# A change to a kernel

A Trainium2 kernel in Tile for eight cores. Each change is traced through the code before it is run; then its result is given, and at the end why.

## The inputs

From the reference program:

~~~python
D_MODEL = 1024
BATCH = 1
SEQ = 1024
DEPTH = 1
N_HEADS_ATTN = 8
HEAD_DIM = 64
D_ATTN = N_HEADS_ATTN * HEAD_DIM
Q_BLOCK = 128
D_SSM = D_MODEL // 2
SSM_GROUP = 16
N_SSM_GROUPS = D_SSM // SSM_GROUP
SSM_STATE = 64
DT_MIN = 1e-3
DT_MAX = 1e-1
N_EXPERT_GROUPS = 4
EXPERTS_PER_GROUP = 8
N_EXPERTS = N_EXPERT_GROUPS * EXPERTS_PER_GROUP
TOP_K = 2
D_EXPERT = D_MODEL // 4
D_IN_PROJ = 3 * D_ATTN + N_HEADS_ATTN + D_SSM + 2 * D_MODEL
EPS = 1e-6
NEG_INF = -1e30
kernel_name = "hybrid_fox_s5_hier_moe_block"
~~~

## The kernel

This version passes the check below. Parts that the changes do not touch are left out, as marked.

~~~python
import concourse.bass as bass
import concourse.tile as tile
from concourse import mybir
BF = mybir.dt.bfloat16
F16 = mybir.dt.float16
F32 = mybir.dt.float32
I32 = mybir.dt.int32
OP = mybir.AluOpType
AF = mybir.ActivationFunctionType
AX = mybir.AxisListType
CORES = ("core_a", "core_b", "hbm")
GROUPS = [list(range(8))]
# ... lines 13 to 31 left out
def bc(ap, axis, n):
    u = ap.unsqueeze(axis)
    shape = list(u.shape)
    shape[axis] = n
    return u.to_broadcast(shape)
def kernel(tc, ins, outs):
    nc = tc.nc
    V, A, G, PE, SY = nc.vector, nc.scalar, nc.gpsimd, nc.tensor, nc.sync
    out = outs[0]
    pid = SY.partition_id()
    from contextlib import ExitStack
    es = ExitStack()
    with es:
        ET = mybir.EngineType
        es.enter_context(tc.manual_schedule(engines={ET.PE, ET.Activation, ET.DVE, ET.SP, ET.Pool}))
        P = es.enter_context(tc.tile_pool(name="persist", bufs=1))
# ... lines 48 to 51 left out
        def sb(pool, shape, dt, name, tag=None):
            return pool.tile(shape, dt, name=name, tag=tag) if tag else pool.tile(shape, dt, name=name)
        def pt(shape, dt=F32, name="pt"):
            return ps_t.tile(shape, dt, tag="t", name=name)
        def pm(shape=(128, 512), name="pm"):
            return ps_m.tile(list(shape), F32, tag="m", name=name)
        def pa(shape=(128, 2, 512), name="pa"):
            return ps_a.tile(list(shape), F32, tag="a", name=name)
        def rsq_ops(o, x, shape, name):
            t = sb(pA, shape, F32, name + "t")
            y = sb(pA, shape, F32, name + "y")
            ops = [
                lambda: V.tensor_scalar(out=t[:].bitcast(I32), in0=x.bitcast(I32), scalar1=1, scalar2=None, op0=OP.logical_shift_right),
                lambda: V.tensor_scalar(out=y[:].bitcast(I32), in0=t[:].bitcast(I32), scalar1=-1.0, scalar2=float(0x5F3759DF), op0=OP.mult, op1=OP.add),
            ]
            for it in range(2):
                ops += [
                    lambda: V.tensor_tensor(out=t[:], in0=y[:], in1=y[:], op=OP.mult),
                    lambda: V.scalar_tensor_tensor(out=t[:], in0=t[:], scalar=0.5, in1=x, op0=OP.mult, op1=OP.mult),
                    lambda it=it: V.scalar_tensor_tensor(out=o if it else y[:], in0=t[:], scalar=1.5, in1=y[:], op0=OP.subtract, op1=OP.mult),
# ... lines 72 to 83 left out
        pA = pA_cm.__enter__()
        ssa = sb(P, [128, 8, 1], F32, "ssa")
        Tg = sb(P, [128, 8, 2, 128], F16, "Tg")
        ys = sb(P, [128, 8, 64], F16, "ys")
        ya = sb(P, [128, 8, 64], F16, "ya")
        class Link:
# ... lines 90 to 95 left out
                self.n += 1
                inc = self.c.remote_dma_broadcast_einops(dst[:], src[:], remote_sem=sem, **kw)
                self.c.wait_inc(sem, inc, acquire=[dst[:]])
# ... lines 99 to 105 stand in the diff
        wur = sb(pA, [128, 8, 64], BF, "wur")
        wvr = sb(pA, [128, 8, 320], BF, "wvr", "wvr")
        xown = sb(pA, [128, 1024], BF, "xown", "xown")
        xo = sb(P, [128, 1024], BF, "xo")
        gm = sb(P, [128, 8], BF, "gm")
        are = sb(pA, [128, 4], BF, "are")
# ... lines 112 to 114 left out
        B2 = sb(pA, [128, 4, 16], BF, "B2")
        Cs = sb(pA, [64, 128], BF, "Cs")
        dbc = sb(pA, [128, 4, 16], BF, "dbc")
# ... lines 118 to 124 stand in the diff
        for h in range(2):
            s = slice(64 * h, 64 * h + 64)
            A.dma_start(out=aim[s, :], in_=ins["ssm_A_im"].rearrange("o g n -> n (o g)"))
            A.dma_start(out=are[s, :], in_=ins["ssm_A_re"].rearrange("o g n -> n (o g)"))
        for a in range(2):
# ... lines 130 to 139 stand in the diff
        for a in range(2):
            SY.dma_start(out=wvr[:, :, 128 * a:128 + 128 * a], in_=w_in[:, :, bass.ds(pid * 128 + 2056 + 1024 * a, 128)])
        SY.dma_start(out=wvr[:, :, 256:320], in_=w_in[:, :, bass.ds(pid * 64 + 1024, 64)])
        wglu = sb(P, [128, 4, 512], BF, "wglu")
        SY.dma_start(out=wglu[:], in_=ins["w_glu"].rearrange("o (k p) n -> p (o k) n", p=128))
        wpa = sb(P, [128, 4, 1024], BF, "wpa")
        SY.dma_start(out=wpa[:], in_=ins["w_proj_attn"].rearrange("o (k p) n -> p (o k) n", p=128))
        wps = sb(P, [128, 4, 1024], BF, "wps")
        SY.dma_start(out=wps[:], in_=ins["w_proj_ssm"].rearrange("o (k p) n -> p (o k) n", p=128))
        wout = sb(P, [128, 8, 1024], BF, "wout")
        SY.dma_start(out=wout[:], in_=ins["w_out"].rearrange("o (k p) n -> p (o k) n", p=128))
        SY.dma_start(out=xo[:], in_=ins["x"].rearrange("o t d -> (o t) d")[bass.ds(pid * 128, 128), :])
        gfT = sb(P, [128, 8], BF, "gfT")
        SY.dma_start(out=gfT[:], in_=ins["norm_ffn_g"].rearrange("o (k p) -> p (o k)", p=128))
        gfb = sb(P, [128, 1024], BF, "gfb")
        SY.dma_start(out=gfb[:], in_=ins["norm_ffn_g"][0].partition_broadcast(128))
        wr = sb(P, [128, 8, 36], BF, "wr")
        SY.dma_start(out=wr[:, :, 0:4], in_=ins["w_router_group"].rearrange("o (k p) n -> p (o k) n", p=128))
        SY.dma_start(out=wr[:, :, 4:36], in_=ins["w_router_expert"].rearrange("o (k p) n -> p (o k) n", p=128))
        br = sb(P, [128, 36], BF, "br")
        SY.dma_start(out=br[:, 0:4], in_=ins["b_router_group"][0].partition_broadcast(128))
        SY.dma_start(out=br[:, 4:36], in_=ins["b_router_expert"][0].partition_broadcast(128))
        wg = sb(P, [128, 4, 8, 256], BF, "wg")
        wu = sb(P, [128, 4, 8, 256], BF, "wu")
        for e in range(4):
            for t, nm in ((wg, "w_expert_gate"), (wu, "w_expert_up")):
                SY.dma_start(
# ... lines 167 to 169 left out
        idf = sb(P, [128, 128], F32, "idf")
        G.memset(idf[:], 0.0)
        G.affine_select(out=idf[:], in_=idf[:], compare_op=OP.not_equal, fill=1.0, base=0, pattern=[[-1, 128]], channel_multiplier=1)
        idb = sb(P, [128, 128], BF, "idb")
        idh = sb(P, [128, 128], F16, "idh")
        G.tensor_copy(out=idb[:], in_=idf[:])
        io17 = sb(P, [128, 17], F32, "io17")
# ... lines 177 to 180 left out
        G.dma_start(out=Cs[:, 0:64], in_=ins["ssm_C_re"].rearrange("o g c n -> (o g c) n"))
        G.dma_start(out=Cs[:, 64:128], in_=ins["ssm_C_im"].rearrange("o g c n -> (o g c) n"))
        for t, (a, b) in ((B2, ("ssm_B_im", "ssm_B_re")), (B1, ("ssm_B_re", "ssm_B_im"))):
# ... lines 184 to 206 stand in the diff
        A.activation(out=dt_[:], in_=ldt[:], func=AF.Exp)
        whi = sb(pA, [128, 8, 193], F16, "whi", "whi")
        wlo = sb(pA, [128, 8, 129], F16, "wlo", "wlo")
        wfs = sb(pA, [128, 8], F32, "wfs")
        wvg = sb(pA, [128, 8, 320], F16, "wvg")
        xT = sb(P, [128, 8, 1024], BF, "xT", "xTw")
        xTs = xT[:].rearrange("p k (c j) -> p k c j", j=8)
        zu = sb(pA, [128, 8, 64], F32, "zu")
        sq = sb(pA, [128, 8, 128], F32, "sq", "sq")
        ssqk = sb(pA, [128, 8, 2], F32, "ssqk")
        fl = sb(pA, [128, 8], F32, "fl")
        zph = {}
# ... lines 219 to 225 stand in the diff
                A.copy(out=xTs[:, :, :, j], in_=tp[:])
        def zslot(j):
            if j < 4:
                return 0, j
            return j // 2 - 1, j % 2
        def zhi(j):
            g, m = zslot(j)
            if m == 0:
                zph[g] = pa((128, 4, 256), "zp") if g < 2 else pm((128, 2, 256), "zp2")
# ... lines 235 to 240 left out
        def zmm(j):
            zhi(j)
            zlo(j)
# ... lines 244 to 247 left out
        def zuc(g):
            a, b = GR[g]
            A.copy(out=zu[:, a:b, :], in_=zph[g][:, 0:b - a, 129:193])
        def zred(g):
            a, b = GR[g]
            V.tensor_reduce(out=ssqk[:, a:b, :], in_=sq[:, a:b, :].rearrange("p j (a d) -> p j a d", a=2), axis=AX.X, op=OP.add)
        xtile(0, V)
        for k in range(4):
            A.mul(whi[:, k, 0:128], wqk[:, k].rearrange("p a n -> p (a n)"), gmf[:, k:k + 1])
        for k in range(4, 8):
            V.tensor_scalar(out=whi[:, k, 0:128], in0=wqk[:, k].rearrange("p a n -> p (a n)"), scalar1=gmf[:, k:k + 1], scalar2=None, op0=OP.mult)
        G.tensor_tensor(out=whi[:, :, 129:193], in0=wur[:], in1=bc(gm[:], 2, 64), op=OP.mult)
        V.tensor_tensor(out=wfs[:], in0=wf[:, :, 0], in1=gmf[:], op=OP.mult)
        V.tensor_copy(out=whi[:, :, 128], in_=wfs[:])
        for k in range(8):
            V.scalar_tensor_tensor(out=wlo[:, k, 0:128], in0=wqk[:, k].rearrange("p a n -> p (a n)"), scalar=gmf[:, k:k + 1], in1=whi[:, k, 0:128], op0=OP.mult, op1=OP.subtract)
            if k == 0:
                V.tensor_tensor(out=wlo[:, :, 128], in0=wfs[:], in1=whi[:, :, 128], op=OP.subtract)
        zhi(0)
        xtile(1, A)
        junk = sb(pA, [128, 1024], BF, "junk", "junk")
        ssn = sb(pA, [128, 1], F32, "ssn")
        A.activation(out=junk[:], in_=xown[:], func=AF.Square, accum_out=ssn[:])
        link.send(ssa, ssn, repeat="R p f -> S p R f")
        ard = sb(pA, [128, 4], F32, "ard")
        V.tensor_tensor(out=ard[:], in0=are[:], in1=dt_[:], op=OP.mult)
        trn = sb(pA, [128, 4], F32, "trn")
        V.scalar_tensor_tensor(out=trn[:], in0=aim[:], scalar=1.0 / TWO_PI, in1=dt_[:], op0=OP.mult, op1=OP.mult)
        pw = sb(pA, [128, 4, 17], F32, "pw")
        V.tensor_tensor(out=pw[:], in0=bc(ard[:], 2, 17), in1=bc(io17[:], 1, 4), op=OP.mult)
        ph = sb(pA, [128, 4, 17], F32, "ph")
        V.tensor_tensor(out=ph[:], in0=bc(trn[:], 2, 17), in1=bc(io17[:], 1, 4), op=OP.mult)
        f8 = sb(pA, [128, 4], F32, "f8")
        f8r = sb(pA, [128, 4], F32, "f8r")
        V.tensor_scalar(out=f8[:], in0=trn[:], scalar1=8.0, scalar2=None, op0=OP.mult)
        mag = sb(pA, [128, 4, 17], F32, "mag")
        A.activation(out=mag[:], in_=pw[:], func=AF.Exp)
        def trig_args(src, n, name):
            r = sb(pA, [128, 4, n], F32, name + "r", name + "rs")
            q = sb(pA, [128, 4, n], F32, name + "q")
            a = sb(pA, [128, 4, n], F32, name + "a")
            return (r, q, a), [
                lambda: V.tensor_scalar(out=q[:], in0=src, scalar1=MAGIC, scalar2=-MAGIC, op0=OP.add, op1=OP.add),
                lambda: V.tensor_tensor(out=r[:], in0=src, in1=q[:], op=OP.subtract),
                lambda: V.scalar_tensor_tensor(out=a[:], in0=r[:], scalar=-1.0, in1=r[:], op0=OP.mult, op1=OP.min),
            ]
        def trig_act(r, q, a):
            A.activation(out=q[:], in_=r[:], func=AF.Sin, scale=TWO_PI * 0.9999999)
            A.activation(out=a[:], in_=a[:], func=AF.Sin, scale=TWO_PI, bias=hpi[:])
            return q, a
        tg, tg_ops = trig_args(ph[:], 17, "tg")
        weave([
            lambda: V.tensor_scalar(out=f8r[:], in0=f8[:], scalar1=MAGIC, scalar2=-MAGIC, op0=OP.add, op1=OP.add),
            lambda: V.tensor_tensor(out=f8[:], in0=f8[:], in1=f8r[:], op=OP.subtract),
        ], tg_ops)
        io128 = sb(P, [128, 128], F32, "io128")
        G.iota(io128[:], pattern=[[1, 128]], base=1, channel_multiplier=0, allow_small_or_imprecise_dtypes=True)
        ph2 = sb(pA, [128, 4, 128], F32, "ph2", "ph2")
        G.tensor_tensor(out=ph2[:], in0=bc(f8[:], 2, 128), in1=bc(io128[:], 1, 4), op=OP.mult)
        sn, cs = trig_act(*tg)
        zlo(0)
        xtile(2, V)
        tw, tw_ops = trig_args(ph2[:], 128, "tw")
        zmm(1)
        xtile(3, A)
        den = sb(pA, [128, 4], F32, "den")
        t4 = sb(pA, [128, 4], F32, "t4")
        weave(tw_ops, [
            lambda: V.tensor_tensor(out=den[:], in0=are[:], in1=are[:], op=OP.mult),
            lambda: V.tensor_tensor(out=t4[:], in0=aim[:], in1=aim[:], op=OP.mult),
            lambda: V.tensor_tensor(out=den[:], in0=den[:], in1=t4[:], op=OP.add),
            lambda: V.reciprocal(out=den[:], in_=den[:]),
        ])
        SIN, COS = trig_act(*tw)
        A.preload_act_table_set("natural_log_exp_and_others")
        A.mul(B2[0:64], B2[0:64], -1.0)
        Pr = sb(pA, [128, 4, 17], F32, "Pr")
        Pi = sb(pA, [128, 4, 17], F32, "Pi")
        G.tensor_tensor(out=Pr[:], in0=mag[:], in1=cs[:], op=OP.mult)
        G.tensor_tensor(out=Pi[:], in0=mag[:], in1=sn[:], op=OP.mult)
# ... lines 328 to 333 left out
        G.tensor_scalar(out=a1[:], in0=Pr[:, :, 1], scalar1=-1.0, scalar2=None, op0=OP.add)
        G.tensor_tensor(out=t5[:], in0=Pi[:, :, 1], in1=aim[:], op=OP.mult)
        G.tensor_tensor(out=t6[:], in0=Pi[:, :, 1], in1=are[:], op=OP.mult)
        G.tensor_tensor(out=t4[:], in0=a1[:], in1=are[:], op=OP.mult)
        G.tensor_tensor(out=t7[:], in0=a1[:], in1=aim[:], op=OP.mult)
        G.tensor_tensor(out=t4[:], in0=t4[:], in1=t5[:], op=OP.add)
        G.tensor_tensor(out=t6[:], in0=t6[:], in1=t7[:], op=OP.subtract)
        G.tensor_tensor(out=wre[:], in0=t4[:], in1=den[:], op=OP.mult)
        G.tensor_tensor(out=wim[:], in0=t6[:], in1=den[:], op=OP.mult)
# ... lines 343 to 346 left out
        wreb, wimb = bc(wre[:], 2, 8), bc(wim[:], 2, 8)
        G.tensor_tensor(out=Er[:], in0=Pr[:, :, 9:17], in1=wreb, op=OP.mult)
        G.tensor_tensor(out=e1[:], in0=Pi[:, :, 9:17], in1=wimb, op=OP.mult)
        G.tensor_tensor(out=Ei[:], in0=Pr[:, :, 9:17], in1=wimb, op=OP.mult)
        G.tensor_tensor(out=e2_[:], in0=Pi[:, :, 9:17], in1=wreb, op=OP.mult)
        G.tensor_tensor(out=Er[:], in0=Er[:], in1=e1[:], op=OP.subtract)
        G.tensor_tensor(out=Ei[:], in0=Ei[:], in1=e2_[:], op=OP.add)
        def cplx(o, r, i, x1, x2, op, n, name):
            ta = sb(pA, [128, 4, n, 16], F32, name, "cxa")
            tb = sb(pA, [128, 4, n, 16], F32, name + "b", "cxb")
            G.tensor_tensor(out=ta[:], in0=bc(r, 3, 16), in1=bc(x1, 2, n), op=OP.mult)
            G.tensor_tensor(out=tb[:], in0=bc(i, 3, 16), in1=bc(x2, 2, n), op=OP.mult)
            G.tensor_tensor(
                out=o.rearrange("p g n c -> p g (n c)"),
                in0=ta[:].rearrange("p g n c -> p g (n c)"),
                in1=tb[:].rearrange("p g n c -> p g (n c)"), op=op)
        tri = sb(P, [128, 128], F32, "tri")
        G.memset(tri[:], 1.0)
        G.affine_select(out=tri[:], in_=tri[:], compare_op=OP.is_gt, fill=0.0, base=0, pattern=[[1, 128]], channel_multiplier=-1)
        G.tensor_copy(out=idh[:], in_=idf[:])
        Bpow = sb(pA, [128, 4, 8, 16], F16, "Bpow")
        cplx(Bpow[:], Er[:], Ei[:], B1[:], B2[:], OP.add, 8, "bt")
        Bsh = sb(pA, [128, 4, 240], F16, "Bsh")
        G.memset(Bsh[:], 0.0)
        G.tensor_copy(out=Bsh[:, :, 112:128], in_=Bpow[:, :, 7, :])
        zmm(2)
        xtile(4, V)
        zmm(3)
        xtile(5, A)
# ... lines 376 to 378 left out
        A.copy(out=Cn[:, 0, 0:64], in_=Cs[:, 0:64])
        A.mul(Cn[:, 0, 64:128], Cs[:, 64:128], -1.0)
        A.mul(Cn[:, 1, 0:64], Cs[:, 64:128], -1.0)
        A.mul(Cn[:, 1, 64:128], Cs[:, 0:64], -1.0)
        sel = sb(pA, [128, 8], F32, "sel")
        sel16 = sb(pA, [128, 16], F32, "sel16")
        V.tensor_reduce(out=sel[:], in_=idf[:].rearrange("p (b a) -> p b a", a=16), axis=AX.X, op=OP.add)
        V.tensor_reduce(out=sel16[:], in_=idf[:].rearrange("p (b a) -> p a b", a=16), axis=AX.X, op=OP.add)
        bff = sb(pA, [128, 1], F32, "bff")
        V.tensor_copy(out=bff[:], in_=bf_[:])
        gqk = sb(pA, [128, 64], F32, "gqk")
        V.scalar_tensor_tensor(out=gqk[:], in0=gq[:], scalar=0.125, in1=gk[:], op0=OP.mult, op1=OP.mult)
        msx = sb(pA, [128, 8], F32, "msx")
        emsx = sb(pA, [128, 8], F32, "emsx")
        rstd = sb(pA, [128, 8], F32, "rstd")
        qk = sb(pA, [128, 8, 2, 64], F32, "qk")
        rqk = sb(pA, [128, 8, 2], F32, "rqk")
        def nat(ap):
            return ap.rearrange("p (c j) -> p j c", j=8)
        def qk_stat(a, b):
            hs = slice(a, b)
            return [lambda: V.scalar_tensor_tensor(out=ssqk[:, hs], in0=ssqk[:, hs], scalar=1.0 / 64, in1=bc(emsx[:, hs], 2, 2), op0=OP.mult, op1=OP.add)] + rsq_ops(rqk[:, hs, :], ssqk[:, hs, :], [128, b - a, 2], "rq%d" % a)
        def qk_apply(a, b, gs):
            hs = slice(a, b)
            def kpart(g):
                c, d = GR[g]
                V.tensor_tensor(out=qk[:, c:d, 1], in0=zph[g][:, 0:d - c, 64:128], in1=bc(rqk[:, c:d, 1], 2, 64), op=OP.mult)
                if d == b:
                    A.copy(out=Tk[:, hs, 64:128], in_=qk[:, hs, 1])
            def qpart(g, j):
                V.scalar_tensor_tensor(out=qk[:, j, 0], in0=zph[g][:, j - GR[g][0], 0:64], scalar=rqk[:, j, 0:1], in1=gqk[:], op0=OP.mult, op1=OP.mult)
                if j == b - 1:
                    A.copy(out=Tq[:, hs, 0:64], in_=qk[:, hs, 0])
            return [lambda g=g: kpart(g) for g in gs] + [lambda g=g, j=j: qpart(g, j) for g in gs for j in range(*GR[g])] + [
                lambda: V.tensor_tensor(out=Tk[:, hs, 0:64], in0=qk[:, hs, 1], in1=Tk[:, hs, 64:128], op=OP.subtract),
                lambda: V.tensor_tensor(out=Tq[:, hs, 64:128], in0=qk[:, hs, 0], in1=Tq[:, hs, 0:64], op=OP.subtract),
            ]
        def qk_ka(h, name):
            ka = pt([64, 4, 128], F16, name)
            for j in range(4):
                PE.transpose(ka[:, j, :], Tk[:, 4 * h + j, 64:128], idh[:])
            return ka
        def qk_tqk(h, name):
            t = pm((128, 512), name)[:].bitcast(F16).rearrange("p (a j n) -> p a j n", a=2, j=4)
            for a, src in ((0, Tq), (1, Tk)):
                for j in range(4):
                    PE.transpose(t[:, a, j, :], src[:, 4 * h + j, :], idh[:])
            return t[:, 0], t[:, 1]
# ... lines 427 to 449 stand in the diff
        weave(qk_stat(0, 4), [
            lambda: V.tensor_tensor(out=fl[:, 0:4], in0=zph[0][:, :, 128], in1=rstd[:, 0:4], op=OP.mult),
        ] + [lambda k=k: V.tensor_scalar(out=wvg[:, k, :], in0=wvr[:, k, :], scalar1=gmf[:, k:k + 1], scalar2=None, op0=OP.mult) for k in range(5, 8)])
# ... lines 453 to 455 left out
        V.tensor_copy(out=rtok[:], in_=rtp[:])
        zred(1)
        zmm(6)
# ... lines 459 to 473 stand in the diff
        mkk = sb(P, [128, 128], BF, "mkk")
        G.memset(mkk[:], 0.0)
# ... lines 476 to 495 stand in the diff
        V.scalar_tensor_tensor(out=fa[:], in0=fl[:], scalar=-1.0, in1=fl[:], op0=OP.mult, op1=OP.min)
# ... lines 497 to 512 stand in the diff
        tq0, tk0 = qk_tqk(0, "tqk0")
# ... lines 514 to 519 stand in the diff
        cr = sb(pA, [128, 8], F32, "cr")
        weave(qk_stat(4, 8), [
            lambda: V.tensor_scalar(out=fl[:], in0=fl[:], scalar1=0.0, scalar2=None, op0=OP.min),
            lambda: V.tensor_tensor(out=fa[:], in0=fa[:], in1=fl[:], op=OP.subtract),
            lambda: V.tensor_tensor_scan(out=cc[:], data0=one8[:], data1=fa[:], initial=0.0, op0=OP.mult, op1=OP.add),
        ])
        PE.matmul(cpx[:, 0:1], tri[:], cc[:, 7:8], start=True, stop=True)
        up = pt([128, 4, 128], F16, "up")
        for g in range(4):
            PE.transpose(up[:, g, :], uP[:, g].rearrange("p j c -> p (j c)"), idh[:])
# ... lines 530 to 536 stand in the diff
            lambda: V.tensor_copy(out=Tc[:, :, 64], in_=cc[:]),
            lambda: V.tensor_tensor(out=cr[:], in0=cc[:], in1=Tc[:, :, 64], op=OP.subtract),
# ... lines 539 to 552 stand in the diff
        tq1, tk1 = qk_tqk(1, "tqk1")
        in2p = pm((128, 4, 128), "in2p")
# ... lines 555 to 638 stand in the diff
        mtp = pt((128, 4, 128), F32, "mtp")
        for g in range(4):
            for j in range(8):
# ... lines 642 to 701 stand in the diff
        iocap = sb(P, [128, CAP], F16, "iocap")
        G.iota(iocap[:], pattern=[[1, CAP]], base=0, channel_multiplier=0, allow_small_or_imprecise_dtypes=True)
        hold = DR.tile([1, 64], F16, name="hold")
        SY.dma_start(out=hold[:], in_=ya[0:1, 0, :])
        wd = sb(P, [128, 4, 2, 1024], BF, "wd", "xTw")
        for e in range(4):
            SY.dma_start(
# ... lines 709 to 712 left out
        wrf = sb(P, [128, 8, 36], F32, "wrf")
        wrc = sb(P, [128, 8, 72], F16, "wrc")
        G.tensor_tensor(out=wrf[:], in0=wr[:], in1=bc(gfT[:], 2, 36), op=OP.mult)
        G.tensor_copy(out=wrc[:, :, 0:36], in_=wrf[:])
        G.tensor_tensor(out=wrc[:, :, 36:72], in0=wrf[:], in1=wrc[:, :, 0:36], op=OP.subtract)
# ... lines 718 to 724 stand in the diff
            for r in range(8):
                PE.transpose(tgp[:, r, :], Tg[:, r, a, :], idh[:])
            A.copy(out=Tgc[:, a], in_=tgp)
        mixS = sb(pA, [128, 8, 128], F16, "mixS", "junk")
        mixA = sb(pA, [128, 8, 128], F16, "mixA", "wlo")
        yaT = sb(pA, [128, 4, 128], F16, "yaT", "wqk")
        yaf = ya[:].rearrange("p r c -> p (r c)")
        pps = pa((128, 8, 128), "pps")
# ... lines 733 to 743 stand in the diff
            for c in range(4):
                for k in range(4):
                    PE.matmul(ppa[:, c, :], wpa[:, k, (4 * h + c) * 128:(4 * h + c + 1) * 128], yaT[:, k, :], start=(k == 0), stop=(k == 3))
            V.scalar_tensor_tensor(out=mixA[:, hs], in0=Tgc[:, 0, hs], scalar=1.0, in1=ppa[:], op0=OP.add, op1=OP.mult)
            V.tensor_tensor(out=mixA[:, hs], in0=mixA[:, hs], in1=mixS[:, hs], op=OP.add)
        xop = [pt((128, 512), F32, "xop%d" % h) for h in range(2)]
# ... lines 750 to 755 left out
        pA = pC
# ... lines 757 to 764 left out
        XH = sb(pC, [128, 8, 128], F16, "XH", "mixS")
# ... lines 766 to 768 left out
        xnp = [pm((128, 4, 128), "xnp%d" % h) for h in range(2)]
        r2 = sb(pC, [128, 1], F32, "r2")
        r2s = sb(pC, [128, 1], F32, "r2s")
        for h in range(2):
            cs_ = slice(h * 512, (h + 1) * 512)
            V.scalar_tensor_tensor(out=x2[:, cs_], in0=xop[h][:], scalar=0.5, in1=xo[:, cs_], op0=OP.mult, op1=OP.add)
            for k in range(4):
                PE.transpose(xnp[h][:, k, :], x2[:, (4 * h + k) * 128:(4 * h + k + 1) * 128], idf[:])
            A.activation(out=jk2, in_=x2[:, cs_], func=AF.Square, accum_out=ss2[:, h:h + 1])
            A.copy(out=XH[:, 4 * h:4 * h + 4], in_=xnp[h][:])
        G.tensor_tensor(out=xnf, in0=x2[:], in1=gfb[:], op=OP.mult)
        V.tensor_tensor(out=XL[:, 0:4], in0=xnp[0][:], in1=XH[:, 0:4], op=OP.subtract)
        V.tensor_tensor(out=r2s[:], in0=ss2[:, 0:1], in1=ss2[:, 1:2], op=OP.add)
        V.tensor_scalar(out=r2s[:], in0=r2s[:], scalar1=1.0 / 1024, scalar2=EPS, op0=OP.mult, op1=OP.add)
        weave(rsq_ops(r2[:], r2s[:], [128, 1], "r2"), [
            lambda: V.tensor_tensor(out=XL[:, 4:8], in0=xnp[1][:], in1=XH[:, 4:8], op=OP.subtract)])
        rp = pt((128, 72), F32, "rp")
# ... lines 786 to 788 left out
        A.mul(xn16[:], xnf, r2[:])
        L = sb(pC, [128, 36], F32, "L")
        L1 = sb(pC, [128, 36], F32, "L1")
        V.scalar_tensor_tensor(out=L1[:], in0=rp[:, 36:72], scalar=r2[:], in1=br[:], op0=OP.mult, op1=OP.add)
        V.scalar_tensor_tensor(out=L[:], in0=rp[:, 0:36], scalar=r2[:], in1=L1[:], op0=OP.mult, op1=OP.add)
        gmx = sb(pC, [128, 1], F32, "gmx")
        V.tensor_reduce(out=gmx[:], in_=L[:, 0:4], axis=AX.X, op=OP.max)
        gn = sb(pC, [128, 4], F32, "gn")
        gn2 = sb(pC, [128, 4], F32, "gn2")
        V.tensor_scalar(out=gn[:], in0=L[:, 0:4], scalar1=gmx[:], scalar2=None, op0=OP.subtract)
        ge = sb(pC, [128, 4], F32, "ge")
        gsum = sb(pC, [128, 1], F32, "gsum")
        A.activation(out=ge[:], in_=gn[:], func=AF.Exp, accum_out=gsum[:])
        V.tensor_scalar(out=gn2[:], in0=gn[:], scalar1=0.0, scalar2=-1e30, op0=OP.not_equal, op1=OP.mult)
        Em = sb(pC, [128, 32], F32, "Em")
        V.tensor_tensor(out=Em[:].rearrange("p (g e) -> p g e", g=4), in0=L[:, 4:36].rearrange("p (g e) -> p g e", g=4), in1=bc(gn2[:], 2, 8), op=OP.add)
        m8 = sb(pC, [128, 8], F32, "m8")
        V.max(out=m8[:], in_=Em[:])
        M = sb(pC, [128, 32], F16, "M")
        V.tensor_scalar(out=M[:], in0=Em[:], scalar1=m8[:, 1:2], scalar2=None, op0=OP.is_ge)
        nm1 = sb(pC, [128, 1], F32, "nm1")
        V.tensor_scalar(out=nm1[:], in0=m8[:, 0:1], scalar1=-1.0, scalar2=None, op0=OP.mult)
        pp = pt((128, 32), F32, "pp")
# ... lines 812 to 814 left out
        V.tensor_scalar(out=pos[:], in0=M[:], scalar1=-1000.0, scalar2=1000.0, op0=OP.mult, op1=OP.add)
        V.tensor_tensor(out=posm[:], in0=pp[:], in1=pos[:], op=OP.add)
        Pm = sb(pC, [128, 32, CAP], F16, "Pm")
        for h in range(2):
            hs = slice(16 * h, 16 * h + 16)
            V.tensor_tensor(out=Pm[:, hs], in0=bc(posm[:, hs], 2, CAP), in1=bc(iocap[:], 1, 16), op=OP.is_equal)
        Ex = sb(pC, [128, 32], F32, "Ex")
        A.activation(out=Ex[:], in_=Em[:], func=AF.Exp, bias=nm1[:])
        e2 = sb(pC, [128, 1], F32, "e2")
        A.activation(out=e2[:], in_=m8[:, 1:2], func=AF.Exp, bias=nm1[:])
        XD = [sb(pC, [128, 8, 4, NS], F16, "XD%d" % i) for i in range(2)]
        Pf = Pm[:].rearrange("p e s -> p (e s)")
        for k in range(8):
            o = XD[k // 4][:, :, k % 4, :].rearrange("p (h c) s -> p h c s", h=2)
            for h in range(2):
                dp = (pm((128, NSL // 2), "dp") if h == 0 else pt((128, NSL // 2), F32, "dp"))
# ... lines 831 to 834 left out
                else:
                    A.copy(out=o[:, 1], in_=i_)
# ... lines 837 to 839 left out
        V.tensor_scalar(out=e2[:], in0=e2[:], scalar1=1.0, scalar2=gsum[:], op0=OP.add, op1=OP.mult)
        V.reciprocal(out=e2[:], in_=e2[:])
        V.tensor_scalar(out=e2[:], in0=e2[:], scalar1=0.5, scalar2=None, op0=OP.mult)
        Wh = sb(pC, [128, 32], F16, "Wh")
        V.scalar_tensor_tensor(out=Wh[:], in0=Ex[:], scalar=e2[:], in1=M[:], op0=OP.mult, op1=OP.mult)
# ... lines 845 to 883 left out
        V.tensor_tensor(out=PW[:], in0=Pm[:], in1=bc(Wh[:], 2, CAP), op=OP.mult)
# ... lines 885 to 888 left out
        A.copy(out=QT[:], in_=qtp[:])
# ... lines 890 to 911 left out
~~~

## The check

Each version is built for the chip and then run in the instruction-level simulator with its race detector on. The run must end, and the outputs must be finite and agree with the reference within bounds. A version can fail by a data race, a semaphore race, a deadlock, NaN or inf, wrong values, a read of memory that it has not written, or a refusal by the build. The simulator fills memory that was never written with NaN and refuses most reads of bytes that still belong to an earlier tile. Tile gives a tile its slot at its first write; tiles of one tag take their slots in the order in which the code first writes them, while other ready work may be reordered; a deadlock over slots is found when the kernel is built. The race detector takes semaphore waits and drains, with what follows from them, as order. Queue order serves between TensorE's matmuls and transposes, except in the row-tile case below; on another engine it does not order a compute instruction's write after an earlier compute instruction's read, whatever the distance. It also counts as data races, when nothing orders them, two engines on one PSUM bank and 32-partition quadrant, reads included; two matmuls from different row tiles of one tiling mode into one bank and quadrant; and two Pool instructions in which different Q7 cores both read or both write the same 16 partitions, the cores being counted from each operand's start partition. A wait on an engine's compute instruction covers its earlier compute instructions. Most reads of SBUF or PSUM bytes last written under another tensor's name are refused, padding included.

## Change 1, to the kernel above

~~~diff
--- before.py
+++ after.py
@@ -99,7 +99,7 @@
             def close(self):
                 self.cm.__exit__(None, None, None)
         link = Link([ssa, Tg, ys, ya])
-        xs = sb(pA, [128, 8, 1024], BF, "xs", "big")
+        xs = [sb(pA, [128, 2, 1024], BF, "xs%d" % i, "xs%d" % i) for i in range(4)]
         xr = ins["x"].rearrange("o (p j) d -> p (o j) d", j=8)
         wqk = sb(pA, [128, 8, 2, 64], BF, "wqk", "wqk")
         wf = sb(pA, [128, 8, 1], BF, "wf")
@@ -118,7 +118,7 @@
         gq = sb(pA, [128, 64], BF, "gq")
         gk = sb(pA, [128, 64], BF, "gk")
         bf_ = sb(pA, [128, 1], BF, "bfg")
-        SY.dma_start(out=xs[:, 0, :], in_=xr[:, 0, :])
+        SY.dma_start(out=xs[0][:, 0, :], in_=xr[:, 0, :])
         A.dma_start(out=gm[:], in_=ins["norm_mix_g"].rearrange("o (k p) -> p (o k)", p=128))
         A.dma_start(out=ldt[:], in_=ins["ssm_log_dt"][0].partition_broadcast(128))
         A.preload_act_table_set("natural_log_exp_and_others")
@@ -130,10 +130,10 @@
             SY.dma_start(out=wqk[:, :, a, :], in_=w_in[:, :, bass.ds(pid * 64 + 512 * a, 64)])
         SY.dma_start(out=wur[:], in_=w_in[:, :, bass.ds(pid * 64 + 1544, 64)])
         SY.dma_start(out=wf[:], in_=w_in[:, :, bass.ds(pid + 1536, 1)])
-        SY.dma_start(out=xs[:, 1, :], in_=xr[:, 1, :])
+        SY.dma_start(out=xs[0][:, 1, :], in_=xr[:, 1, :])
         SY.dma_start(out=xown[:], in_=xr[:, bass.ds(pid, 1), :].rearrange("p j d -> p (j d)"))
         for j in range(2, 8, 2):
-            SY.dma_start(out=xs[:, j:j + 2, :], in_=xr[:, j:j + 2, :])
+            SY.dma_start(out=xs[j // 2][:], in_=xr[:, j:j + 2, :])
         SY.dma_start(out=gq[:], in_=ins["q_norm_g"][0].partition_broadcast(128))
         SY.dma_start(out=gk[:], in_=ins["k_norm_g"][0].partition_broadcast(128))
         SY.dma_start(out=bf_[:], in_=ins["b_forget"][0].partition_broadcast(128))
@@ -184,23 +184,18 @@
             G.dma_start(out=t[0:64], in_=ins[a].rearrange("o g n c -> n (o g) c"))
             G.dma_start(out=t[64:128], in_=ins[b].rearrange("o g n c -> n (o g) c"))
         G.dma_start(out=dbc[:].rearrange("p g c -> p (g c)"), in_=ins["ssm_D"][0].partition_broadcast(128))
-        qA = sb(pA, [69, 1024], F16, "qA")
-        kA = sb(pA, [69, 1024], F16, "kA")
+        qA = sb(pA, [67, 1024], F16, "qA")
+        kA = sb(pA, [67, 1024], F16, "kA")
         qB = sb(pA, [128, 1024], F16, "qB")
         kB = sb(pA, [128, 1024], F16, "kB")
-        Tm = sb(pA, [128, 8, 69], F16, "Tm")
         Tq = sb(pA, [128, 8, 128], F16, "Tq")
         Tk = sb(pA, [128, 8, 128], F16, "Tk")
-        Tc = sb(pA, [128, 8, 69], F16, "Tc")
+        Tc = sb(pA, [128, 8, 67], F16, "Tc")
         one8 = sb(pA, [128, 8], F32, "one8")
-        VG = sb(pA, [128, 8, 321], F16, "VG")
+        Vt = sb(pA, [128, 8, 64], F16, "Vt")
         V.memset(one8[:], 1.0)
-        V.memset(qA[64:69, :], 16.0)
-        V.memset(Tm[:], 0.0)
-        V.memset(Tm[:, :, 64:67], 16.0)
+        V.memset(qA[64:67, :], 16.0)
         V.memset(Tc[:], 0.0)
-        V.memset(Tc[:, :, 67:69], 16.0)
-        V.memset(VG[:, :, 320:321], 1.0)
         gmf = sb(pA, [128, 8], F32, "gmf")
         dt_ = sb(pA, [128, 4], F32, "dt_")
         A.copy(out=gmf[:], in_=gm[:])
@@ -219,7 +214,7 @@
         def xtile(j, eng):
             tp = pt([128, 8, 128], BF, "tp")
             for k in range(8):
-                PE.transpose(tp[:, k, :], xs[:, j, k * 128:(k + 1) * 128], idb[:])
+                PE.transpose(tp[:, k, :], xs[j // 2][:, j % 2, k * 128:(k + 1) * 128], idb[:])
             if eng is V:
                 V.tensor_copy(out=xTs[:, :, :, j], in_=tp[:])
             else:
@@ -427,23 +422,23 @@
         V.tensor_scalar(out=msx[:], in0=ssa[:, :, 0], scalar1=1.0 / 1024, scalar2=EPS, op0=OP.mult, op1=OP.add)
         weave(rsq_ops(rstd[:], msx[:], [128, 8], "rt"), [
             lambda: V.tensor_scalar(out=emsx[:], in0=msx[:], scalar1=EPS, scalar2=None, op0=OP.mult)])
+        zmm(4)
+        xtile(6, V)
         zred(0)
         Rx = sb(pA, [128, 16, 8], F32, "Rx")
         V.tensor_tensor(out=Rx[:], in0=bc(sel16[:], 2, 8), in1=bc(rstd[:], 1, 16), op=OP.mult)
-        zmm(4)
-        xtile(6, V)
+        xtile(7, A)
+        zmm(5)
         cp = pm((128, 2, 128), "cp")
         cpb = cp[:].rearrange("p a n -> p (a n)").bitcast(BF)
         for i in range(2):
             PE.transpose(cpb[:, 64 * i:64 * i + 64], Cn[:, i, :], idb[0:64, 0:64])
-        xtile(7, A)
         Y12 = sb(pA, [128, 2, 4, 16], F32, "Y12")
         A.copy(out=Y12[:].rearrange("p a g c -> p (a g c)"), in_=cpb[:, 0:128])
         Cpow = sb(pA, [128, 4, 9, 16], F16, "Cpow")
         cplx(Cpow[:], Pr[:, :, 0:9], Pi[:, :, 0:9], Y12[:, 0], Y12[:, 1], OP.add, 9, "ct")
         for k in range(5):
             A.mul(wvg[:, k, :], wvr[:, k, :], gmf[:, k:k + 1])
-        zmm(5)
         rtok = sb(pA, [128, 8], F32, "rtok")
         rtp = pm((128, 8), "rtp")
         PE.matmul(rtp[:], Rx[:].rearrange("p a j -> p (a j)"), sel[:], start=True, stop=True)
@@ -459,15 +454,17 @@
         btp = pt([128, 4, 128], F16, "btp")
         for g in range(4):
             PE.transpose(btp[:, g, :], Bpow[:, g].rearrange("p j c -> p (j c)"), idh[:])
-        BT = sb(pA, [128, 4, 128], F16, "BT")
-        BT2 = sb(pA, [128, 4, 128], F16, "BT2")
-        A.copy(out=BT[:], in_=btp[:])
-        A.copy(out=BT2[:, :, 0:64], in_=btp[:, :, 64:128])
-        A.mul(BT2[:, :, 64:128], btp[:, :, 0:64], -1.0)
         V.tensor_tensor(out=fl[:, 4:6], in0=zph[1][:, 0:2, 128], in1=rstd[:, 4:6], op=OP.mult)
         zmm(7)
         zsq(2)
         zuc(2)
+        VC = sb(pA, [128, 4, 129], F16, "VC")
+        VS = sb(pA, [128, 4, 129], F16, "VS")
+        uP = sb(pA, [128, 4, 8, 16], F16, "uP")
+        G.tensor_tensor(
+            out=uP[:].rearrange("p g j c -> p j g c"),
+            in0=zu[:].rearrange("p j (g c) -> p j g c", g=4),
+            in1=bc(bc(rstd[:], 2, 4), 3, 16), op=OP.mult)
         mkq = sb(P, [128, 128], BF, "mkq")
         G.memset(mkq[:], 0.0)
         G.affine_select(out=mkq[:], in_=mkq[:], compare_op=OP.is_ge, fill=-1e30, base=0, pattern=[[-1, 128]], channel_multiplier=1)
@@ -476,20 +473,11 @@
         G.affine_select(out=mkk[:], in_=mkk[:], compare_op=OP.is_ge, fill=-1e30, base=0, pattern=[[1, 128]], channel_multiplier=-1)
         dia = sb(pA, [128, 4, 128], F16, "dia")
         G.tensor_tensor(out=dia[:].rearrange("p g (j c) -> p g j c", c=16), in0=bc(idf[:].rearrange("p (j c) -> p j c", c=16), 1, 4), in1=bc(dbc[:], 2, 8), op=OP.mult)
-        VC = sb(pA, [128, 4, 129], F16, "VC")
-        VS = sb(pA, [128, 4, 129], F16, "VS")
         rho = sb(pA, [128, 4, 128], F32, "rho")
         G.tensor_copy(out=rho[:], in_=bc(mag[:, :, 8], 2, 128))
         G.memset(rho[:, :, 0:1], 0.0)
         G.memset(VC[:, :, 0:1], 0.0)
         G.memset(VS[:, :, 0:1], 0.0)
-        uP = sb(pA, [128, 4, 8, 16], F16, "uP")
-        G.tensor_tensor(
-            out=uP[:].rearrange("p g j c -> p j g c"),
-            in0=zu[:].rearrange("p j (g c) -> p j g c", g=4),
-            in1=bc(bc(rstd[:], 2, 4), 3, 16), op=OP.mult)
-        Cpow2 = sb(pA, [128, 4, 8, 16], F16, "Cpow2")
-        cplx(Cpow2[:], Pr[:, :, 1:9], Pi[:, :, 1:9], Y12[:, 1], Y12[:, 0], OP.subtract, 8, "c2t")
         fa = sb(pA, [128, 8], F32, "fa")
         V.tensor_tensor(out=fl[:, 6:8], in0=zph[2][:, :, 128], in1=rstd[:, 6:8], op=OP.mult)
         V.tensor_scalar(out=fl[:], in0=fl[:], scalar1=bff[:], scalar2=None, op0=OP.add)
@@ -497,16 +485,16 @@
         zred(2)
         A.activation(out=fa[:], in_=fa[:], func=AF.Exp)
         A.activation(out=fa[:], in_=fa[:], func=AF.Ln, bias=1.0)
+        A.preload_act_table_set("exp_and_others")
         cc = sb(pA, [128, 8], F32, "cc")
         def vgates(i, vg, ks=range(8)):
             for k in ks:
                 PE.matmul(vg, xT[:, k, i * 128:(i + 1) * 128], wvg[:, k, :], start=(k == 0), stop=(k == 7))
         def vgout(i, vg):
-            A.activation(out=VG[:, i, 0:320], in_=vg, func=AF.Copy, scale=rtok[:, i:i + 1])
-        def vstep(i):
-            vg = pm((128, 320), "vg")
-            vgates(i, vg[:])
-            vgout(i, vg[:])
+            A.activation(out=Tg_s[:, i].rearrange("p a n -> p (a n)"), in_=vg[:, 0:256], func=AF.Tanh, scale=grt[:, i:i + 1])
+            V.tensor_scalar(out=Vt[:, i], in0=vg[:, 256:320], scalar1=rtok[:, i:i + 1], scalar2=None, op0=OP.mult)
+        Tg_s = sb(P, [128, 8, 2, 128], F16, "Tg_s")
+        grt = sb(pA, [128, 8], F32, "grt")
         vg01 = pa(name="vg01")
         vgates(0, vg01[:, 0, 0:320])
         ka0 = qk_ka(0, "ka0")
@@ -514,6 +502,11 @@
         A.copy(out=nat(qA[0:64, :])[:, 0:4], in_=tq0[0:64])
         A.copy(out=nat(kA[0:64, :])[:, 0:4], in_=ka0[:])
         A.copy(out=nat(kB[:])[:, 0:4], in_=tk0)
+        BT = sb(pA, [128, 4, 128], F16, "BT")
+        BT2 = sb(pA, [128, 4, 128], F16, "BT2")
+        A.copy(out=BT[:], in_=btp[:])
+        A.copy(out=BT2[:, :, 0:64], in_=btp[:, :, 64:128])
+        A.mul(BT2[:, :, 64:128], btp[:, :, 0:64], -1.0)
         vgates(1, vg01[:, 1, 0:320], range(3))
         cpx = pt((128, 2), F32, "cpx")
         cex = sb(pA, [128, 1], F32, "cex")
@@ -530,7 +523,6 @@
         vgates(1, vg01[:, 1, 0:320], range(3, 8))
         U = sb(pA, [128, 4, 128], F16, "U")
         A.copy(out=U[:], in_=up[:])
-        vgout(0, vg01[:, 0, 0:320])
         weave(qk_apply(4, 8, [1, 2]), [
             lambda: V.tensor_copy(out=cex[:], in_=cpx[:, 0:1]),
             lambda: V.tensor_scalar(out=cc[:], in0=cc[:], scalar1=cex[:], scalar2=1.0 / 16, op0=OP.add, op1=OP.mult),
@@ -539,14 +531,16 @@
             lambda: V.tensor_copy(out=Tc[:, :, 65], in_=cr[:]),
             lambda: V.tensor_tensor(out=Tc[:, :, 66], in0=cr[:], in1=Tc[:, :, 65], op=OP.subtract),
             lambda: V.tensor_copy(out=nat(qB[:])[:, 0:4], in_=tq0),
+            lambda: V.tensor_scalar(out=grt[:], in0=rtok[:], scalar1=0.5, scalar2=None, op0=OP.mult),
         ])
         in1p = pm((128, 4, 128), "in1p")
         for g in range(4):
             PE.matmul(in1p[:, g, :], BT[:, g, :], U[:, g, :], start=True, stop=True)
         in1s = sb(pA, [128, 4, 128], F32, "in1s", "ph2")
         A.copy(out=in1s[:], in_=in1p[:])
+        vgout(0, vg01[:, 0, 0:320])
         vgout(1, vg01[:, 1, 0:320])
-        tcc = pt([69, 8, 128], F16, "tcc")
+        tcc = pt([67, 8, 128], F16, "tcc")
         for j in range(8):
             PE.transpose(tcc[:, j, :], Tc[:, j, :], idh[:])
         ka1 = qk_ka(1, "ka1")
@@ -555,84 +549,70 @@
         for g in range(4):
             PE.matmul(in2p[:, g, :], BT2[:, g, :], U[:, g, :], start=True, stop=True)
         V.tensor_copy(out=nat(kA[0:64, :])[:, 4:8], in_=ka1[:])
-        A.copy(out=nat(kA[64:69, :]), in_=tcc[64:69])
+        V.tensor_copy(out=nat(qB[:])[:, 4:8], in_=tq1)
+        A.copy(out=nat(kA[64:67, :]), in_=tcc[64:67])
         A.copy(out=nat(qA[0:64, :])[:, 4:8], in_=tq1[0:64])
         in2s = sb(pA, [128, 4, 128], F32, "in2s", "twrs")
         A.copy(out=in2s[:], in_=in2p[:])
         A.copy(out=nat(kB[:])[:, 4:8], in_=tk1)
         mx = sb(pA, [128, 8], F32, "mx")
-        mr = sb(pA, [128, 8], F32, "mr")
-        PT = sb(pA, [128, 8, 1024], F16, "PT", "big")
+        rs = sb(pA, [128, 8], F32, "rs")
+        rl = sb(pA, [128, 8], F32, "rl")
+        Pq = [sb(pA, [128, 1024], F16, "Pq%d" % i, "xs%d" % i) for i in range(2)]
+        PT = [sb(pA, [128, 8, 128], F16, "PT%d" % i, "xs%d" % (2 + i)) for i in range(2)]
         o_s = sb(P, [128, 8, 64], F16, "o_s")
-        rl = sb(pA, [128, 8], F32, "rl")
+        y0 = sb(pA, [128, 512], F32, "y0", "cxa")
+        y1 = sb(pA, [128, 512], F32, "y1", "cxb")
         def att_lp(i):
             lp = pa(name="lp")
             lpf = lp[:].rearrange("p a b -> p (a b)")
             n = (i + 1) * 128
+            qs = slice(i * 128, n)
             for c0 in range(0, n, 512):
                 c1 = min(n, c0 + 512)
                 last = c1 == n
-                PE.matmul(lpf[:, c0:c1], qA[0:67, i * 128:(i + 1) * 128], kA[0:67, c0:c1], start=True, stop=not last)
+                PE.matmul(lpf[:, c0:c1], qA[:, qs], kA[:, c0:c1], start=True, stop=False)
+                PE.matmul(lpf[:, c0:c1], qB[:, qs], kB[:, c0:c1], start=False, stop=not last)
                 if last:
-                    PE.matmul(lpf[:, i * 128:n], idb[:], mkq[:], start=False, stop=True)
-            return lpf
-        def att_mx(i, lpf):
-            V.tensor_reduce(out=mx[:, i:i + 1], in_=lpf[:, 0:(i + 1) * 128], axis=AX.X, op=OP.max)
-        def att_m(h):
-            hs = slice(4 * h, 4 * h + 4)
-            V.tensor_scalar(out=mr[:, hs], in0=mx[:, hs], scalar1=-1.0 / 16, scalar2=None, op0=OP.mult)
-            V.tensor_copy(out=Tm[:, hs, 67], in_=mr[:, hs])
-            V.tensor_tensor(out=Tm[:, hs, 68], in0=mr[:, hs], in1=Tm[:, hs, 67], op=OP.subtract)
-        def att_mp(h):
-            mp = pt([69, 512], F16, "mp")
-            for i in range(4):
-                PE.transpose(mp[:, i * 128:(i + 1) * 128], Tm[:, 4 * h + i, :], idh[:])
-            V.tensor_copy(out=qA[64:69, 512 * h:512 * h + 512], in_=mp[64:69, :])
-        def att_s(h, j):
-            q0 = max(512 * h, 128 * j)
-            q1 = 512 * h + 512
-            n = q1 - q0
-            sp_ = pm(name="sp_")
-            diag = q0 == 128 * j
-            PE.matmul(sp_[:, 0:n], kA[:, j * 128:(j + 1) * 128], qA[:, q0:q1], start=True, stop=False)
-            PE.matmul(sp_[:, 0:n], kB[:, j * 128:(j + 1) * 128], qB[:, q0:q1], start=False, stop=not diag)
-            if diag:
-                PE.matmul(sp_[:, 0:128], idb[:], mkk[:], start=False, stop=True)
-            A.activation(out=PT[:, j, q0:q1], in_=sp_[:, 0:n], func=AF.Exp)
-        def att_pv(h):
-            op_ = pt((128, 4, 65), F32, "op_")
-            for i in range(4 * h, 4 * h + 4):
-                for j in range(i + 1):
-                    PE.matmul(op_[:, i % 4, :], PT[:, j, i * 128:(i + 1) * 128], VG[:, j, 256:321], start=(j == 0), stop=(j == i))
-            return op_
-        def att_o(h, op_):
-            hs = slice(4 * h, 4 * h + 4)
-            V.reciprocal(out=rl[:, hs], in_=op_[:, :, 64])
-            V.tensor_tensor(out=o_s[:, hs, :], in0=op_[:, :, 0:64], in1=bc(rl[:, hs], 2, 64), op=OP.mult)
+                    PE.matmul(lpf[:, qs], idb[:], mkq[:], start=False, stop=True)
+            V.tensor_reduce(out=mx[:, i:i + 1], in_=lpf[:, 0:n], axis=AX.X, op=OP.max, negate=True)
+            A.activation(out=Pq[i % 2][:, 0:n], in_=lpf[:, 0:n], func=AF.Exp, bias=mx[:, i:i + 1], accum_out=rs[:, i:i + 1])
+        def att_tr(i):
+            tp = pt([128, 8, 128], F16, "ptp")
+            for j in range(i + 1):
+                PE.transpose(tp[:, j, :], Pq[i % 2][:, j * 128:(j + 1) * 128], idh[:])
+            if i % 2:
+                V.tensor_copy(out=PT[i % 2][:, 0:i + 1], in_=tp[:, 0:i + 1])
+            else:
+                A.copy(out=PT[i % 2][:, 0:i + 1], in_=tp[:, 0:i + 1])
+        def att_pv(i):
+            op_ = pm((128, 64), "op_")
+            for j in range(i + 1):
+                PE.matmul(op_[:], PT[i % 2][:, j, :], Vt[:, j, :], start=(j == 0), stop=(j == i))
+            V.reciprocal(out=rl[:, i:i + 1], in_=rs[:, i:i + 1])
+            V.tensor_scalar(out=o_s[:, i, :], in0=op_[:], scalar1=rl[:, i:i + 1], scalar2=None, op0=OP.mult)
+        def vstep(i):
+            vg = pm((128, 320), "vg")
+            vgates(i, vg[:])
+            vgout(i, vg)
         MT = sb(pA, [128, 4, 128], F16, "MT")
         m12 = sb(pA, [128, 2, 4, 128], F32, "m12", "sq")
         m1, m2 = m12[:, 0], m12[:, 1]
         ys_s = sb(P, [128, 8, 64], F16, "ys_s")
-        Tg_s = sb(P, [128, 8, 2, 128], F16, "Tg_s")
-        lps = {}
         G.tensor_tensor(out=m1, in0=in1s[:], in1=COS[:], op=OP.mult)
         G.tensor_tensor(out=m2, in0=in2s[:], in1=SIN[:], op=OP.mult)
         G.tensor_tensor(out=m1, in0=m1, in1=m2, op=OP.add)
-        for i in range(4):
-            lps[i] = att_lp(i)
-            att_mx(i, lps[i])
-        att_m(0)
-        V.tensor_copy(out=nat(qB[:])[:, 4:8], in_=tq1)
-        lps[4] = att_lp(4)
+        Cpow2 = sb(pA, [128, 4, 8, 16], F16, "Cpow2")
+        cplx(Cpow2[:], Pr[:, :, 1:9], Pi[:, :, 1:9], Y12[:, 1], Y12[:, 0], OP.subtract, 8, "c2t")
+        att_lp(0)
+        att_lp(1)
         vstep(2)
-        att_mp(0)
-        att_mx(4, lps[4])
-        lps[5] = att_lp(5)
-        for j in range(4):
-            att_s(0, j)
-        att_mx(5, lps[5])
-        lps[6] = att_lp(6)
-        att_mx(6, lps[6])
+        att_tr(0)
+        att_lp(2)
+        vstep(3)
+        att_pv(0)
+        att_tr(1)
+        att_lp(3)
         V.tensor_tensor_scan(out=m2.rearrange("p g k -> p (g k)"), data0=rho[:].rearrange("p g k -> p (g k)"), data1=m1.rearrange("p g k -> p (g k)"), initial=0.0, op0=OP.mult, op1=OP.add)
         G.tensor_tensor(out=VS[:, :, 1:129], in0=m2, in1=SIN[:], op=OP.mult)
         V.tensor_tensor(out=VC[:, :, 1:129], in0=m2, in1=COS[:], op=OP.mult)
@@ -642,60 +622,57 @@
                 PE.matmul(mtp[:, g, j * 16:128], Bsh[:, g, 112 - 16 * j:240 - 16 * j], Cpow[:, g, 0:8 - j, :].rearrange("p d c -> p (d c)"), start=(j == 0), stop=False)
             PE.matmul(mtp[:, g, :], idh[:], dia[:, g, :], start=False, stop=True)
         A.copy(out=MT[:], in_=mtp[:])
-        lps[7] = att_lp(7)
-        att_mx(7, lps[7])
-        vstep(3)
-        A.preload_act_table_set("gelu_apprx_tanh_and_others")
-        A.activation(out=Tg_s[:, 0:4].rearrange("p i a n -> p i (a n)"), in_=VG[:, 0:4, 0:256], func=AF.Tanh, scale=0.5)
+        att_pv(1)
+        att_tr(2)
+        att_lp(4)
+        vstep(4)
+        att_pv(2)
         yp = pt((128, 4, 128), F32, "yp")
         for g in range(4):
             PE.matmul(yp[:, g, :], U[:, g, :], MT[:, g, :], start=True, stop=False)
             PE.matmul(yp[:, g, :], VC[:, g, 0:128], Cpow[:, g, 1:9, :].rearrange("p d c -> p (d c)"), start=False, stop=False)
             PE.matmul(yp[:, g, :], VS[:, g, 0:128], Cpow2[:, g].rearrange("p d c -> p (d c)"), start=False, stop=True)
+        ypf = yp[:].rearrange("p g k -> p (g k)")
+        A.copy(out=y0[:], in_=ypf)
+        V.tensor_tensor(out=y1[:], in0=y0[:], in1=y0[:], op=OP.mult)
+        V.tensor_scalar(out=y1[:], in0=y1[:], scalar1=0.044715, scalar2=1.0, op0=OP.mult, op1=OP.add)
+        V.tensor_tensor(out=y1[:], in0=y1[:], in1=y0[:], op=OP.mult)
+        A.activation(out=y1[:], in_=y1[:], func=AF.Tanh, scale=0.7978845608028654)
+        att_tr(3)
+        att_lp(5)
+        vstep(5)
         for g in range(4):
-            A.activation(out=ys_s[:, :, 16 * g:16 * g + 16], in_=yp[:, g, :].rearrange("p (j c) -> p j c", j=8), func=AF.Gelu_apprx_tanh)
-        A.preload_act_table_set("exp_and_others")
+            gs = slice(128 * g, 128 * g + 128)
+            V.scalar_tensor_tensor(out=ys_s[:, :, 16 * g:16 * g + 16], in0=y1[:, gs].rearrange("p (j c) -> p j c", j=8), scalar=1.0, in1=y0[:, gs].rearrange("p (j c) -> p j c", j=8), op0=OP.add, op1=OP.mult)
         link.send(ys, ys_s, rearrange="R (S a) j c -> S (a j) R c")
-        att_m(1)
-        op0 = att_pv(0)
-        att_mp(1)
-        att_o(0, op0)
-        grt = sb(pA, [128, 8], F32, "grt")
-        V.tensor_scalar(out=grt[:], in0=rtok[:], scalar1=0.5, scalar2=None, op0=OP.mult)
-        def vstep2(i):
-            vg = pm((128, 320), "vg")
-            vgates(i, vg[:])
-            A.activation(out=Tg_s[:, i].rearrange("p a n -> p (a n)"), in_=vg[:, 0:256], func=AF.Tanh, scale=grt[:, i:i + 1])
-            V.tensor_scalar(out=VG[:, i, 256:320], in0=vg[:, 256:320], scalar1=rtok[:, i:i + 1], scalar2=None, op0=OP.mult)
-        att_s(1, 0)
-        vstep2(4)
-        att_s(1, 1)
-        vstep2(5)
-        att_s(1, 2)
-        vstep2(6)
-        att_s(1, 3)
-        vstep2(7)
+        att_pv(3)
+        att_tr(4)
+        att_lp(6)
+        vstep(6)
+        att_pv(4)
+        att_tr(5)
+        att_lp(7)
+        vstep(7)
         link.send(Tg, Tg_s, rearrange="R p S a t -> S p R a t")
+        att_pv(5)
+        att_tr(6)
         ysf = ys[:].rearrange("p r c -> p (r c)")
         glu = sb(pA, [128, 3, 4, 128], F16, "glu", "whi")
         ysT, ys2T = glu[:, 0], glu[:, 1]
         ys2 = glu[:, 2].rearrange("p k n -> p (k n)")
-        att_s(1, 4)
         t0 = pt([128, 4, 128], F16, "t0")
         for k in range(4):
             PE.transpose(t0[:, k, :], ysf[:, k * 128:(k + 1) * 128], idh[:])
         V.tensor_copy(out=ysT, in_=t0[:])
-        att_s(1, 5)
-        att_s(1, 6)
-        glp = pt((128, 512), F32, "glp")
+        att_pv(6)
+        glp = pm((128, 512), "glp")
         for k in range(4):
             PE.matmul(glp[:], ysT[:, k, :], wglu[:, k, :], start=(k == 0), stop=(k == 3))
-        att_s(1, 7)
         glt = sb(pA, [128, 512], F32, "glt", "xown")
-        A.activation(out=glt[:], in_=glp[:], func=AF.Tanh, scale=0.5)
+        A.activation(out=glt[:], in_=glp[:], func=AF.Tanh, scale=0.25)
+        att_tr(7)
         V.scalar_tensor_tensor(out=ys2, in0=glt[:], scalar=1.0, in1=ysf, op0=OP.add, op1=OP.mult)
-        op1 = att_pv(1)
-        att_o(1, op1)
+        att_pv(7)
         link.send(ya, o_s, rearrange="R p S f -> S p R f")
         trih = sb(P, [128, 128], F16, "trih")
         G.tensor_copy(out=trih[:], in_=tri[:])
@@ -718,7 +695,7 @@
         t1 = pt([128, 4, 128], F16, "t1")
         for k in range(4):
             PE.transpose(t1[:, k, :], ys2[:, k * 128:(k + 1) * 128], idh[:])
-        V.tensor_scalar(out=ys2T, in0=t1[:], scalar1=0.5, scalar2=None, op0=OP.mult)
+        V.tensor_scalar(out=ys2T, in0=t1[:], scalar1=0.25, scalar2=None, op0=OP.mult)
         Tgc = sb(pA, [128, 2, 8, 128], F16, "Tgc", "wvr")
         for a in (1, 0):
             tgp = pm((128, 512), "tgp")[:].bitcast(F16).rearrange("p (r n) -> p r n", r=8)
@@ -733,11 +710,11 @@
         for c in range(8):
             for k in range(4):
                 PE.matmul(pps[:, c, :], wps[:, k, c * 128:(c + 1) * 128], ys2T[:, k, :], start=(k == 0), stop=(k == 3))
-        V.scalar_tensor_tensor(out=mixS[:], in0=Tgc[:, 1], scalar=1.0, in1=pps[:], op0=OP.add, op1=OP.mult)
         t2 = pt([128, 4, 128], F16, "t2")
         for k in range(4):
             PE.transpose(t2[:, k, :], yaf[:, k * 128:(k + 1) * 128], idh[:])
         V.tensor_copy(out=yaT[:], in_=t2[:])
+        V.scalar_tensor_tensor(out=mixS[:], in0=Tgc[:, 1], scalar=1.0, in1=pps[:], op0=OP.add, op1=OP.mult)
         for h in range(2):
             hs = slice(4 * h, 4 * h + 4)
             ppa = pm((128, 4, 128), "ppa")
~~~

### Trace

1. The diff, hunk by hunk.
 - `xs` [128,8,1024] in tag `big` becomes four [128,2,1024] tiles, tags `xs0`..`xs3`. The DMAs and `xtile` are re-indexed.
 - `qA`/`kA` go from 69 to 67 rows and `Tc` to 67 columns. `Tm` and `VG` go; `Vt` [128,8,64] comes.
 - `zmm(4)`, `xtile(6)`, `xtile(7)`, `zmm(5)` move earlier.
 - `BT`/`BT2` copies move behind the `tk0` copy; `uP` moves up; `Cpow2` moves down.
 - `exp_and_others` is preloaded after Ln; the gelu set load goes.
 - `vgout` does Tanh into `Tg_s` and writes `Vt`; `grt` moves into a weave.
 - Attention becomes `att_lp`/`att_tr`/`att_pv` per query tile, with `Pq` in `xs0`/`xs1`, `PT` in `xs2`/`xs3`.
 - Gelu is composed from Tanh with `y0` (tag `cxa`) and `y1` (tag `cxb`). Scales 0.5 become 0.25; `glp` moves to `pm`; `mixS` moves after `yaT`.

2. `xs` split. j=0 and j=1 load `xs[0][:, 0]` and `xs[0][:, 1]`; the loop j=2,4,6 loads `xs[1]`, `xs[2]`, `xs[3]` whole, shape [128,2,1024] on both sides. `xtile(7)` reads `xs[3][:, 1, ...]`, which is row j=7. All eight rows have a writer under their own name.

3. Shared tags. `Pq0` takes `xs0` at its first write in `att_lp(0)`; the last reader of `xs[0]` is `xtile(1)`. `PT1` takes `xs3`, last read by `xtile(7)`, well before `att_tr(1)`. Each slot is 4096 bytes; the new tiles are 2048. Together the four slots equal the old 16 KiB. `VG` (5136 B) and `Tm` (1104 B) leave and `Vt` (1024 B) arrives, so visible space shrinks.

4. `cxa`/`cxb`: could `y0` be written before the cplx temporaries? `y0` is named early, but its first write is `A.copy(out=y0[:], in_=ypf)`, after `cplx(Cpow2...)` in the code. `yp` itself reads `Cpow2`. The slot is 4·9·16·4 = 2304 B against 2048. No cycle: that cplx needs only `Pr`, `Pi`, `Y12`, and follows the `m1` work on Pool, which needs `in1s`, `in2s`, `COS` and `SIN`.

5. PSUM `pt` slots with the delayed `BT` copies. `xop` keeps two `pt` tiles alive at once, so there are at least two slots. Does holding `btp` longer block `ka0`? Printed order: `btp`, `ka0`, then `cpx`, `up`. `ka0` takes the slot that `xtile(7)`'s A copy freed. ScalarE then runs the `qA`, `kA`, `kB` copies and then the three `BT` copies, all ahead of `cpx`. Those copies need only `tq0`, `ka0`, `btp`, whose transposes precede `cpx` on TensorE. Both slots are therefore free at `cpx` and `up`; `tcc` and `ka1` follow after `cex` and `U` are read.

6. `pa` and `pm` slots. `vg01` is now released at `vgout(1)`, printed before `att_lp(0)`. `zph[1]` is last read in `qk_apply(4, 8, [1, 2])`, also before. Each `lp` tile is read by one reduce and one Exp in the same `att_lp`. In `pm`: `zp2` and `tq0` are released by the weave before `in1p`; each `vg`, `op_`, `glp` is drained by the lines next to it. `xnp` holds two `pm` tiles, so two slots exist. No printed reader of an old tile stands behind a write that needs its slot.

7. The moved z work. `zmm(4)` needs `xtile(4)`, `zmm(5)` needs `xtile(5)`, both printed earlier. `zred(0)` on VectorE now follows the `xtile(6)` copy, which depends only on PE transposes. `Y12` still follows the `xtile(7)` copy on ScalarE, now with its transposes ahead of `cp` on PE. The `zsq(1)` and `zuc(1)` calls are not printed; their input is only produced earlier than before.

8. Operand rows. `tcc` is [67,8,128] and the transpose input `Tc[:, j, :]` is 128×67. `kA[64:67]` receives `tcc[64:67]`, both starting at partition 64. `qA[64:67]` is 16.0 and columns 64..66 of `Tc` are split from `cc`, scaled by 1/16: product 16·cc/16. Rows 67 and 68 carried only the max, now handled by the Exp bias. Every row 0..66 of `qA` and `kA` is written for all eight j before `att_lp(0)`, since `nat` with 0:4 and 4:8 covers 1024 tokens. `qB` 4:8 and `kB` 4:8 are also copied before it.

9. `att_lp`, i=0: n=128, one chunk, `qA·kA` start, `qB·kB`, then `idb·mkq` on columns 0:128. i=4: chunks 0:512 and 512:640, the mask on 512:640 in the second bank. i=7: 512:1024, mask on 896:1024. The Trainium skill's PSUM page says a first matmul clears its bank's bits; each chunk is one bank with one start. `Tq` holds (hi, lo) and `Tk` (lo, hi), so `qB·kB` adds both cross terms. `mkq` keeps p−k ≥ 0 with queries on partitions, the right orientation. K=67 and K=128 both exceed 64 rows from partition 0, so no separate row tiles are used.

10. Reduce and Exp. `negate=True` must give −max for bias `mx`. Whether the builder takes this argument is not shown; the use is consistent with it. VectorE reads `lpf`, then ScalarE reads it with `bias=mx[:, i:i + 1]`, so the data dependence orders the two readers of the bank. Exp is at most 1, safe in F16; `rs` is F32.

11. Loops over `Pq`/`PT`. Order: lp0, lp1, tr0, lp2, pv0, tr1, lp3, pv1, tr2, lp4, pv2, tr3, lp5, pv3, tr4, lp6, pv4, tr5, lp7, pv5, tr6, pv6, tr7, pv7. lp2 overwrites `Pq0` after tr0; tr2 overwrites `PT0` after pv0; tr7 overwrites `PT1` after pv5. tr(i) reads 0:n of `Pq` just written, and pv(i) reads j ≤ i of `PT`, written as 0:i+1. No stale columns are read. `Vt[:, i]` is written by `vgout(i)`: 0 and 1 early, 2 and 3 before pv0, 4 before pv2, 7 before pv5. `PT[:, j, :]` has keys on partitions, as does `Vt[:, j, :]`.

12. `vgout` has ScalarE and VectorE reading one bank of `vg`. Could they collide? Both are accesses to one tensor, and Tile serializes a same-bank pair of two engines within a tensor. `grt` is written in the weave before `vgout(0)`; `rtok` earlier.

13. Gelu. `y1` = tanh(0.79788·x·(1+0.044715x²)), so `ys_s` = (1+tanh)·x is twice gelu. The gate argument was 0.5·z; with doubled input, 0.25. `ys2` is doubled twice, and `t1` scales by 0.25. Values close. The layout `y1[:, gs]` as (j c) matches the old `yp[:, g, :]` view.

14. Tables: after `exp_and_others`, the printed ScalarE functions are Copy, Tanh, Exp, Square and the multiplications by `A.mul`. The Trainium skill's ScalarE page puts tanh in that set, and cheap fillers in every set. The sends remain `ssa`, `ys`, `Tg`, `ya`, each source fully written first. `mixS` after `yaT` only reorders VectorE; `pps` stays held until `mixS`, and no printed `pa` write intervenes.

15. Weighing. No fault was found. The riskiest new access is the late release of `btp`, closed by the `BT` copies printed ahead of `cpx`; next are the `Pq`/`PT` double buffers, closed by the order in step 11. What remains uncertain is `negate` and lines left out. The forecast is that the version builds, ends and agrees with the reference.

Verdict before the run: it passes the check (chance of passing: 80 in 100).

### Result

The version passed the check.

## Why change 1 passed

A near version read memory that it had not written, or went out of bounds:

~~~text
concourse.bass_interp.WorkerFailure: Worker process crashed during simulation: 1 (exit code 1), 2 (exit code 1), 3 (exit code 1), 4 (exit code 1), 5 (exit code 1), 6 (exit code 1), 7 (exit code 1), 8 (exit code 1)
Worker 1 raised RuntimeError: Attempt to read data for sbuf tensor qB_217 (id: 48) accessed memory that's partially uninitialized
(The other workers' errors are in this exception's `raised`, and on stderr.)
~~~

From that version to this one:

~~~diff
--- before.py
+++ after.py
@@ -550,4 +550,5 @@
             PE.matmul(in2p[:, g, :], BT2[:, g, :], U[:, g, :], start=True, stop=True)
         V.tensor_copy(out=nat(kA[0:64, :])[:, 4:8], in_=ka1[:])
+        V.tensor_copy(out=nat(qB[:])[:, 4:8], in_=tq1)
         A.copy(out=nat(kA[64:67, :]), in_=tcc[64:67])
         A.copy(out=nat(qA[0:64, :])[:, 4:8], in_=tq1[0:64])
~~~

The place where the near version broke was the second half of `qB`. `att_lp` now multiplies `qB[:, qs]` with `kB` for every query tile, and it is the only reader of `qB`. `qB` has two writers: `nat(qB[:])[:, 0:4]` from `tq0` in the weave, and `V.tensor_copy(out=nat(qB[:])[:, 4:8], in_=tq1)`. Since `nat` is `p (c j) -> p j c` with j=8, the value 4:8 selects tokens whose index modulo 8 is 4 to 7. Every block of 128 tokens, even the first, therefore needs both copies.

In the old kernel the second copy stood after `att_m(0)`, because the early `att_lp` used only `qA` and `kA`; `qB` was first read in `att_s`. The change deletes that block, and must put the copy back ahead of `att_lp(0)`. It does, after the `ka1` copy.

The near version differs by just that line, and its run stops with `qB_217` "partially uninitialized": half of each row had been written. The rule, from the message and the check, is that for most reads every byte read must have been last written under that tensor's name. The new reads of `Vt`, `Pq`, `PT`, `rs`, `y0` and `y1` have writers printed before them.

On a chip. No chip run of this version is shown, and a pass in the simulator leaves that open.

The trace in hindsight. The forecast was right. Step 8 decided it: "`qB` 4:8 and `kB` 4:8 are also copied before it." The near version's message confirms that this access needed its line, though step 15 ranked the `btp` release and the `Pq`/`PT` buffers as riskier.

Step 6 holds in "Each `lp` tile is read by one reduce and one Exp in the same `att_lp`": the mask matmul writes the tile, so it adds no reader. Step 11's order agrees with the calls: pv0 follows `vstep(3)`, pv2 follows `vstep(4)`.



The pass settles the doubt over `negate=True` in step 10 and the unprinted lines behind steps 5 and 7, for the build and the simulator only.

To carry over. When a change moves the first read of a tensor earlier and deletes the block that held one of its writers, list all partial writers of that tensor, expand strided views such as `nat`, and check that together they cover the first read.
